# A change to a kernel

A Trainium2 kernel in raw Bass. Each change is traced through the code before it is run; then its result is given, and at the end why.

## The inputs

From the reference program:

~~~python
D_MODEL = 1024
BATCH = 1
SEQ = 1024
DEPTH = 1
N_MEM = 256
A_HEADS = 4
A_HEAD_DIM = 64
A_V_DIM = 2 * A_HEAD_DIM
B_GROUPS = ((128, 1), (512, 4), (2048, 16))
B_HEADS_PER_GROUP = 4
B_HEAD_DIM = 128
C_HEADS = 4
C_HEAD_DIM = 128
N_BRANCHES = 3
BRANCH_WIDTH = 512
D_FF = -(-8 * D_MODEL // (3 * 256)) * 256
Q_BLOCK = 128
EPS = 1e-6
ALIBI_MAX_BIAS = 8.0
A_QK_COLS = A_HEADS * 2 * A_HEAD_DIM
A_V_COLS = A_HEADS * A_V_DIM
B_COLS = len(B_GROUPS) * B_HEADS_PER_GROUP * B_HEAD_DIM
C_Q_COLS = C_HEADS * C_HEAD_DIM
IN_SIZES = (A_QK_COLS, A_QK_COLS, A_V_COLS, B_COLS, B_COLS, B_COLS, C_Q_COLS)
D_IN = sum(IN_SIZES)
DEPTH_2 = 2
MEM_LEN = 256
HEAD_DIM = 64
N_MIX_HEADS = D_MODEL // HEAD_DIM
N_MEM_HEADS = 4
N_TOK_HEADS = N_MIX_HEADS - N_MEM_HEADS
TOK_WIDTH = N_TOK_HEADS * HEAD_DIM
MEM_WIDTH = N_MEM_HEADS * HEAD_DIM
MIX_WIDTH = TOK_WIDTH + MEM_WIDTH
Q_LORA = 384
KV_LORA = 256
QK_NOPE = 64
QK_ROPE = 32
V_DIM = HEAD_DIM
QK_DIM = QK_NOPE + QK_ROPE
CONV_W = 4
def setup_inputs(seed=0):
    out = dict(first_inputs(seed))
    for name, value in second_inputs(seed + 1).items():
        if name != "x":
            out[name + "_2"] = value
    return out
def setup_inputs(seed=0):
    import zlib
    import numpy as np
    out = dict(_drawn_inputs(seed))
    spreads = {}
    factors = {'norm_mix': 3.367,
     'b_gate': 8.0,
     'a_q_norm': 5.952,
     'a_k_norm': 6.366,
     'a_lambda_k1': 8.0,
     'a_lambda_q2': 8.0,
     'a_subln': 6.578,
     'b_q_norm': 8.0,
     'b_k_norm': 8.0,
     'mem_norm': 8.0,
     'c_q_norm': 8.0,
     'c_k_norm': 8.0,
     'norm_ffn': 3.95,
     'mem_2': 3.108,
     'mla_q_norm_2': 8.0,
     'mla_w_uq_2': 2.713,
     'mla_kv_norm_2': 8.0,
     'lru_conv_b_2': 6.271,
     'lru_b_rgate_2': 64.0,
     'lru_b_igate_2': 64.0,
     'w_mem_kv_2': 2.995,
     'ln_g_2': 3.972,
     'ln_b_2': 3.506}
    for name, (base, spread) in spreads.items():
        noise = np.random.default_rng([zlib.crc32(name.encode()), seed]).standard_normal(out[name].shape)
        drawn = base * np.exp(spread * noise) if base else spread * noise
        out[name] = __import__('jax').numpy.asarray(drawn.astype(out[name].dtype))
    for name, factor in factors.items():
        out[name] = (out[name] * factor).astype(out[name].dtype)
    return out
~~~

## The kernel

This version passes the check below. Parts that the changes do not touch are left out, as marked.

~~~python
import math
from contextlib import ExitStack
import numpy as np
import concourse.bass as bass
from concourse import mybir
from concourse.alu_op_type import AluOpType as ALU
F = mybir.dt.float32
R = mybir.dt.float32r
I32 = mybir.dt.int32
ACT = mybir.ActivationFunctionType
AX = mybir.AxisListType
T = 1024
EPS = 1e-6
LAMBDA_INIT = 0.8 - 0.6 * math.exp(-0.3 * 0)
ALPHA = 4.0 ** 0.25
NEG = -1e30
A_TAB = 385
B_TAB = (772, 384, 384)
GATE_ORDER = (0, 2, 1)
# ... lines 20 to 25 stand in the diff
def weight_plan():
    plan, extra = [], {}
    def add(*parts):
        plan.append(list(parts))
    for c in range(4):
# ... lines 31 to 42 left out
            add(("w_in", 0, 8, [(1536 + o, 128), (3072 + o, 128)]))
        add(("w_in", 0, 8, [(4608 + (4 + j) * 128, 128), (4608 + (8 + j) * 128, 128)]))
        if j % 2 == 0:
            add(("w_in", 0, 8, [(4608 + j * 128, 256)]))
    for g in GATE_ORDER:
# ... lines 48 to 55 stand in the diff
        for f in range(f0, f0 + nf):
            add(("w_ffn_gate", 0, 8, [(f * 128, 128)]), ("w_ffn_up", 0, 8, [(f * 128, 128)]))
        for c in range(2):
            add(("w_ffn_down", f0 * 128, nf, [(512 * c, 512)]))
        f0 += nf
# ... lines 61 to 72 left out
    for c in range(4):
        if c >= 2:
            extra[len(plan)] = c - 2
        add(("w_out_2", c % 2 * 512, 4, [(c // 2 * 512, 512)]))
# ... lines 77 to 80 left out
    for c in range(4):
        if c >= 2:
            extra[len(plan)] = c - 2
        add(("w_out_2", 1024 + c % 2 * 512, 4, [(c // 2 * 512, 512)]))
    return plan, extra
# ... lines 86 to 103 left out
        self.full, self.read, self.before = (filled, use), (drained, use), (drained, use - 1)
# ... lines 105 to 113 left out
class Slots:
    def __init__(self, bufs):
        self.bufs, self.free, self.i = bufs, [[] for _ in bufs], 0
    def take(self):
        i = self.i
        self.i = (i + 1) % len(self.bufs)
        return i, self.bufs[i], flat(self.free[i])
def flat(*signals):
    out = []
    for s in signals:
        if isinstance(s, list):
            out += flat(*s)
        elif s is not None:
            out.append(s)
    return out
# ... lines 129 to 145 left out
def build(nc, d):
    plan, extra = weight_plan()
    sizes = [sum(part_size(p) for p in parts) for parts in plan]
# ... lines 149 to 152 left out
    with ctx:
        sems, counted = {}, {}
        def semaphore(name):
# ... lines 156 to 165 left out
        KB = 1024
# ... lines 167 to 171 left out
        assert 512 + 4 * NCOL + 4 * 448 <= 7 * KB, NCOL
# ... lines 173 to 178 left out
        whi = [at(f"whi{i}", [2048], R, SPL + 16 * KB * i) for i in range(2)]
        wlo = [at(f"wlo{i}", [2048], R, SPL + 16 * KB * i + 8 * KB) for i in range(2)]
        hhi = at("hhi", [8, T], R, H)
        hlo = at("hlo", [8, T], R, H + 32 * KB)
        def rest(name, shape, dtype, off):
            n = 4 * int(np.prod(shape))
            assert REST + off + n <= END, (name, REST + off + n - END)
            return at(name, shape, dtype, REST + off)
        every = [(ctx.enter_context(nc.psum_tensor(f"ps{i}", [128, 512], F)), semaphore(f"filled{i}"),
                  semaphore(f"drained{i}"), [0]) for i in range(8)]
# ... lines 189 to 199 left out
        def load(name, dst, src, *after):
            r = Rec()
            r.dst, r.src, r.after, r.landed = dst, src, flat(*after), signal("ld_" + name, 16)
            emit("load", r)
            return r.landed
        def store(name, dst, src, *after):
            r = Rec()
            r.dst, r.src, r.after, r.landed = dst, src, flat(*after), signal("st_" + name, 16)
            emit("store", r)
            return r.landed
        ws = {"loaded": 0, "split": 0, "used": 0}
        raw_free, spl_free, spl_done = [[], []], [[], []], {}
        ring, n = {}, 0
        for i in range(len(plan)):
# ... lines 214 to 220 stand in the diff
            if i >= len(plan):
                return
            ws["loaded"] += 1
            r = Rec()
            r.buf, r.n, r.raw_free = i % 2, sizes[i], flat(raw_free[i % 2])
            r.src = d["W"][starts[i]:starts[i + 1]].rearrange("(p n) -> p n", p=128)
            r.landed = signal(f"raw{i % 2}", 16)
            emit("w_load", r)
        def bufs_of(i):
# ... lines 230 to 242 stand in the diff
                cut = slice(o, min(o + step, n))
                r.raw, r.hi, r.lo, r.free = raw[b][:, cut], h[:, cut], l[:, cut], free
                r.loaded = (semaphore(f"raw{b}"), 16 * (i // 2 + 1))
                r.by_pool = by_pool
                if by_pool:
                    r.lo_done = signal("w_pool")
                else:
                    r.hi_done, r.lo_done = signal("w_hi"), signal("w_lo")
                spl_done[i] = r.lo_done
                emit("w_split", r)
                if o + step >= n:
                    raw_free[b] = [r.lo_done]
                    w_load()
            for o in range(0, n, step):
                w_todo.append((i, lambda o=o: part(o)))
            if w_eager[0]:
                w_pump(i)
        def w_pump(chunk=-1):
            if w_todo and chunk < 0:
# ... lines 262 to 272 stand in the diff
            def __init__(self):
                self.i = ws["used"]
                ws["used"] += 1
                if self.i == 0:
                    w_split()
                w_pump(self.i)
                self.split = spl_done[self.i]
                self.bufs = bufs_of(self.i)
            def part(self, j):
                o = sum(part_size(p) for p in plan[self.i][:j])
                p = plan[self.i][j]
                n = part_size(p)
                return tuple(w[:, o:o + n].rearrange("p (k c) -> p k c", k=p[2]) for w in self.bufs)
            def done(self, full):
                if self.i in ring:
                    spl_free[ring[self.i]] = [full]
                    w_split()
# ... lines 290 to 299 left out
        def split_half(src, scale, k, hf, *free):
            r = Rec()
            cut = sl(512 * hf, 512)
            r.src, r.hi, r.lo, r.scale = src[:, k, cut], hhi[:, k, cut], hlo[:, k, cut], scale
            r.free = flat(*free)
# ... lines 305 to 307 left out
        def mm3(place, out, lhs, rhs, nk, split, *operands, last=True, blocks=None, start=True, stop=True):
# ... lines 309 to 311 left out
            r.split, r.operands = split, flat(*operands)
# ... lines 313 to 316 left out
        def stat(n):
            if st_n[0] + n > 384:
                st_n[0] = 0
            o = st_n[0]
            st_n[0] += n
            return stats[:, o:o + n]
# ... lines 323 to 329 left out
        t_ident = load("ident", ident[:, :], d["ident"])
        t_hn = signal("half_set")
        emit("half_neg")
        def rstd(r, ss, n, summed):
            r.ss, r.ss_n, r.summed, r.rstd = ss, n, summed, signal("rstd")
        def row_sq(r):
            r.summed = signal("row_squared")
            rstd(r, r.ss, r.n, r.summed)
# ... lines 338 to 341 left out
        def row_T(src, t, ready, dst=None, unmix=False):
# ... lines 343 to 347 left out
            nk = src.shape[-1] // 128
            for q0 in range(0, nk, 4):
                nb = min(4, nk - q0)
                r = Rec()
                r.src, r.nb, r.ready, r.place = src[:, q0 * 128:(q0 + nb) * 128], nb, flat(ready), TB.take()
                r.hi, r.lo = hi_t[:, q0:q0 + nb, cut], lo_t[:, q0:q0 + nb, cut]
# ... lines 354 to 360 left out
        mhi = rest("mhi", [8, 256], R, 48 * KB)
        mlo = rest("mlo", [8, 256], R, 56 * KB)
        min_ = [rest(f"min{i}", [T], F, (64 + 4 * i) * KB) for i in range(2)]
        gbm = rest("gbm", [T], F, 72 * KB)
        t_m = [load(f"mem{t}", min_[t][:, :], d["mem"][t * 128:(t + 1) * 128, :]) for t in range(2)]
        t_gbm = load("gbm", gbm[:, :], d["mem_norm_b"])
        w_load()
        t_cols = load("cols", cols[:, :], d["cols"])
        t_x = {t: load(f"x{t}", xin[t][:, :], mixed_rows(d["x"], t)) for t in range(2)}
        t_gb1 = load("gb1", gb1[:, :], d["norm_mix_b"])
        w_load()
        t_x.update({t: load(f"x{t}", xin[t][:, :], mixed_rows(d["x"], t)) for t in range(2, 8)})
        mT = []
        def m_row(t):
            r = Rec()
            r.src, r.junk, r.ss, r.n, r.loaded = min_[t][:, :], sq[:, :], stat(1), T, [t_m[t]]
# ... lines 377 to 385 left out
        w_split()
# ... lines 387 to 391 left out
        def x_row(t):
            r = Rec()
            r.src, r.junk, r.ss, r.n, r.loaded = xin[t][:, :], sq[:, :], stat(1), T, [t_x[t]]
# ... lines 395 to 406 left out
        junk = rest("junk", [64], F, 88 * KB + 512)
# ... lines 408 to 410 left out
        def tok_groups(ch, part, ntok, nk, pair, width, evac, *ready, row_ready=None):
            w = ch.part(part)
            for t in range(ntok):
                p = DB.take()
                mm3(p, p.ps[:, 0:width], views(pair, sl(t * 128, 128)), views(w, slice(0, width)), nk,
                    ch.split, *ready, row_ready(t) if row_ready else None)
# ... lines 417 to 436 left out
        def qk_out(q):
            q.frees = [flat(free) for _, _, free in q.outs]
            emit("qk_out", q)
            q.done(q.turned.read)
        def qk_evac(t, place, dh, outs, done):
# ... lines 442 to 448 left out
            q.sq, q.nb, q.nb_free, q.sq_free = qk_sq[q.z], qk_n[q.z], flat(qk_n_free[q.z]), flat(qk_sq_free[q.z])
            q.scaled = None
            ss = stat(q.nseg)
# ... lines 452 to 455 left out
            rstd(q, ss, dh, signal("qk_summed"))
# ... lines 457 to 470 left out
        def evac(place, dsts, *free):
            r = Rec()
            r.place, r.dsts, r.free = place, dsts, flat(*free)
            emit("evac", r)
            return place.read
        class Att:
# ... lines 477 to 479 left out
            def scores(self, u):
# ... lines 481 to 484 left out
                u.qk_ready = flat(u.ready())
                for comp in u.comps:
                    np_ = len(comp.pieces)
                    mx = stat(np_)
                    o0 = o = comp.col
                    for p, (q, rhs, bias) in enumerate(comp.pieces):
# ... lines 491 to 500 left out
                    x.den = stat(1)
                    x.nm = mx if np_ == 1 else stat(1)
# ... lines 503 to 510 left out
            def combine(self, u):
                if len(u.comps) == 1:
                    return
                r = stat(2)
# ... lines 515 to 535 left out
            def values(self, u):
                u.v_place = self.ob.take()
                u.v_ready = flat(u.vready, u.v_at() if u.v_at else None)
# ... lines 539 to 637 left out
        t_tabA = {0: load("tabA0", atab[0][:, 0:4 * A_TAB], d["tabA"][0], mT[0].full, mT[1].full)}
# ... lines 639 to 685 left out
        bPT = [rest(f"bPT{i}", [1152], F, o) for i, o in enumerate((53 * KB + 512, 58 * KB, 73 * KB))]
# ... lines 687 to 713 left out
        def projV0(j):
# ... lines 715 to 724 left out
            for s in range(2):
                by_tok = bV0[s][:, :, :].rearrange("p x (s r) -> p r (x s)", r=4)
                for hf in range(2):
                    p = DB.take()
                    m = mm3(p, p.ps[:, :], views(w, sl(s * 128, 128)), views(hpair, sl(hf * 512, 512)), 8, ch.split)
# ... lines 730 to 753 left out
        t_tabA[1] = load("tabA1", atab[1][:, 0:4 * A_TAB], d["tabA"][1], c_free)
# ... lines 755 to 761 left out
        def next_table(h):
            if 1 <= h < 3:
                t_tabA[h + 1] = load(f"tabA{h + 1}", atab[(h + 1) % 2][:, 0:4 * A_TAB], d["tabA"][h + 1], a_units[8 * h - 1].exps)
# ... lines 765 to 767 left out
        for h in range(4):
            for qt in range(8):
                q, k, tb = aq[h % 2], ak[h % 2], atab[h % 2]
                res, at_ = key_order(qt)
                cut = slice(qt * 128, (qt + 1) * 128)
                comps = []
                for c in range(2):
                    half = slice(64 * c, 64 * c + 64)
                    pieces = []
                    for p in (0, 2):
                        step = at_[p + 1] - at_[p]
                        bias = tb[:, at_[p]:at_[p] + 2 * step].rearrange("p (g c) -> p g c", g=2)[:, :, 0:256]
                        pieces.append(([q[half, cut]] * 2, [k[half, 256 * x:256 * x + 256] for x in res[p:p + 2]], bias))
                    comps.append(comp(T * c, pieces))
                u = unit(comps, lambda h=h: [a_fin[h], t_tabA[h]], 64 ** -0.5, 8, 128,
                         [aV[:, 2 * x + y, (h % 2) * 128:(h % 2) * 128 + 128] for x in res for y in range(2)], post_norm, fin_T,
# ... lines 784 to 812 left out
        ohi = rest("ohi", [4, T], R, 48 * KB)
        olo = rest("olo", [4, T], R, 64 * KB)
        scr = Slots([rest(f"scr{i}", [512], F, (80 + 2 * i) * KB + 512) for i in range(4)])
        mix_done, mix_rows, gm = {}, {}, {"branch": None}
        def mix_split(hf, *ks):
            for k in ks:
                mix_rows[k, hf] = split_half(mix, 0.5, k, hf, mix_done[k, hf], gm["gate"])
        def gates():
            for g in GATE_ORDER:
                first = g == GATE_ORDER[0]
                def split_out():
                    for c in range(4):
                        r = Rec()
                        r.src, r.hi, r.lo = orw[:, c, :], ohi[:, c, :], olo[:, c, :]
                        r.free = flat(gm["load"], b_read, gm["branch"])
                        r.hi_done, r.lo_done = signal("out_hi"), signal("out_lo")
                        emit("out_split", r)
                    osp[:] = [r.lo_done]
                    if g != GATE_ORDER[-1]:
                        nxt = GATE_ORDER[GATE_ORDER.index(g) + 1]
                        gm["load"] = load(f"out{nxt}", orw[:, :, :], d["outs"][nxt], (t_outA, t_outB, t_outC)[nxt], osp)
# ... lines 834 to 836 left out
                for dd in range(8):
                    if first and dd == 1:
# ... lines 839 to 841 left out
                    for hf in range(2):
# ... lines 843 to 845 left out
                        mm3(r.gate, r.gate.ps[:, :], views(ch.part(0), slice(0, 128)), views(hpair, r.cut), 8, ch.split)
                        r.si, r.t, r.t_free = scr.take()
                        r.bias = hb_gate[:, g * 8 + dd:g * 8 + dd + 1]
# ... lines 849 to 852 left out
                    waiting.append((dd, ch, halves))
                    if first and dd == 0:
                        continue
                    end = g == GATE_ORDER[-1] and dd == 7
                    for dd_, ch, halves in waiting:
                        for hf, r in enumerate(halves):
# ... lines 859 to 861 left out
                            gm["branch"] = mm3(r.branch, r.branch.ps[:, :], views(ch.part(1), slice(0, 128)),
                                               views((ohi, olo), r.cut), 4, ch.split, osp)
                            r.mix, r.first, r.mix_free = mix[:, dd_, r.cut], first, flat(b_free) if first else []
                            r.mixed = r.branch.read if first else signal("mix_added")
                            emit("gate_mix", r)
                            scr.free[r.si] = [r.mixed]
# ... lines 868 to 873 stand in the diff
        attB = Att([x[:, :] for x in bE], [x[:, :] for x in bPT], [x[:, :] for x in bO], SB2, OB)
        for s_ in (attB.E, attB.PT, attB.O):
            s_.free = [list(a_done) for _ in s_.bufs]
        b_free = a_done
        btab_free = a_done
        boT_free = a_done
        for j in range(4):
            t_tab = load(f"tabB{j}", btab[:, :], d["tabB"][j], btab_free)
# ... lines 882 to 908 left out
            def fills():
# ... lines 910 to 915 left out
                else:
                    for i in range(4):
                        scr.free[i] = [b_fin[3], qk_n_free]
                    gm["load"] = load("out0", orw[:, :, :], d["outs"][0], t_outA, units[7].s_full)
# ... lines 920 to 929 left out
        b_read = [u.fin, u.v_full, u.exps[-1], u.s_full]
        b_free = [b_read, t_outB]
        TB = TB_TWO
        DB = DB_ALL
# ... lines 934 to 943 stand in the diff
                if j not in got:
                    got[j] = [Chunk(), Chunk()]
                return got[j]
            return [lambda: pair(0), lambda: pair(1)]
        def row_tiles(chunks, lhs, blocks, add, finish, by_block=False):
            w_eager[0] = True
            def some(t, p, cs_, todo, n):
                nk = 8 // len(cs_)
                for x, ch in enumerate(cs_):
                    got = [b for b in todo if b[1] // nk == x]
                    if got:
                        rhs = tuple((lambda k, w=w: w[:, k % nk, :]) for w in ch.part(0))
                        m = mm3(p, p.ps[:, :], lhs(t), rhs, 0, ch.split,
# ... lines 957 to 959 left out
            def numbered(t):
                return [(i, k, made) for i, (k, made) in enumerate(blocks(t))]
            for t0 in (0, 4):
                for j in range(2):
                    chs = chunks[j]
                    if by_block and not t0 and not j:
                        places = [DB.take() for t in range(4)]
                        n = len(blocks(0))
                        for i in range(n):
                            for t, p in enumerate(places):
                                some(t, p, chs(), numbered(t)[i:i + 1], n)
                        for t, p in enumerate(places):
# ... lines 972 to 985 left out
        def add_rows(name):
            def add(t, j, p):
                r = Rec()
                r.place, r.o, r.before = p, x1[:, t, j * 512:(j + 1) * 512], flat(x1_done[t])
                emit("row_add", r)
                x1_done[t] = p.read
            return add
        mix_split(0, 5, 6, 7)
# ... lines 994 to 1005 stand in the diff
            row_scale(r)
            yield
            p = row_T(xsf[t % 2][:, :], t, r.scaled)
            h_at[t], xsf_free[t % 2] = p.read, p.full
# ... lines 1010 to 1018 stand in the diff
            cut = slice(hf * 512, hf * 512 + 512)
            r.gate = DB.take()
            mm3(r.gate, r.gate.ps[:, :], views(ch.part(0), slice(0, 128)), views(hpair, cut), 8, ch.split, h_at[4 * hf + 3])
            tick()
            r.up = DB.take()
            m = mm3(r.up, r.up.ps[:, :], views(ch.part(1), slice(0, 128)), views(hpair, cut), 8, ch.split)
# ... lines 1025 to 1028 left out
            r.hi, r.lo = fh[:, cut], fl[:, cut]
# ... lines 1030 to 1034 left out
        for nf in FFN_PARTS:
            got = []
            if f0 == 0:
                chs, taken, made = [Chunk(), Chunk()], [strips.take(), strips.take()], [[], []]
                for hf in range(2):
                    for f in range(2):
                        m2 = f_half(chs[f], taken[f][1], taken[f][2], hf, made[f])
# ... lines 1042 to 1048 stand in the diff
                    ch = Chunk()
                    fi, pair, f_free = strips.take()
                    made = []
                    for hf in range(2):
                        m2 = f_half(ch, pair, f_free, hf, made)
# ... lines 1054 to 1060 left out
            def strips_of(t, got=got):
                return [(k, g[3][t // 4]) for k, g in enumerate(got)]
            f0 += nf
            if f0 < 22:
                add = add_rows("ffn")
                for c in range(2):
                    ch = Chunk()
                    for t in range(8):
                        p = DB.take()
                        m = mm3(p, p.ps[:, :], rows_of(t), views(ch.part(0), slice(0, 512)), nf, ch.split, blocks=strips_of(t))
                        add(t, c, p)
                    ch.done(m)
                for g in got:
                    strips.free[g[0]] = [m]
                if f0 == 18:
                    m2r = rest("m2r", [8, 256], F, 0)
                    t_m2 = load("mem2", m2r[:, :, :], d["mem2T"], m)
                continue
            x2_st, x2_last = {}, {}
            def x2_row(t):
                x2_st[t] = store("x2", mixed_rows(d["x2"], t), x1[:, t, :], x1_done[t])
                yield
                p = row_T(x1[:, t, :], t, x1_done[t], unmix=True)
                h_at[t], x2_last[t] = p.read, p.full
            m2l = rest("m2l", [8, 256], R, 0)
            m2h = rest("m2h", [8, 256], R, 8 * KB)
            m2_hi, m2_lo = signal("m2_hi"), signal("m2_lo")
            emit("m2_split")
            pairs_ = [[Chunk()], [Chunk()]]
            m = row_tiles([lambda: pairs_[0], lambda: pairs_[1]], rows_of, strips_of, add_rows("ffn"), x2_row)
        ffn_done = m
        w_eager[0] = True
        kv = [rest(f"kv{l}", [2, 2, 256], F, (72 + 4 * l) * KB) for l in range(2)]
        kv_tok = [None, None]
        def x2_free():
            return flat(x2_st[7], list(x2_last.values()))
        for l in range(2):
            ch = Chunk()
            for s in range(2):
                p = DB.take()
                m = mm3(p, p.ps[:, 0:256], views(ch.part(0), slice(s * 128, s * 128 + 128)), views((m2h, m2l), slice(0, 256)), 8,
                        ch.split, m2_lo)
# ... lines 1103 to 1108 left out
            drain(tok_groups(ch, 0, 2, 8, (m2h, m2l), 256, ev))
# ... lines 1110 to 1113 left out
        chi = rest("chi", [5, T], R, 32 * KB)
        clo = rest("clo", [5, T], R, 52 * KB)
# ... lines 1116 to 1123 left out
        scr_free = flat(scr.free)
        t_pos = load("pos", pos[:, :], d["pos"], scr_free)
        ang_done, t_rope = signal("angles"), signal("rope")
        rope_free = flat(ffn_done, scr_free)
        emit("rope")
        zt, z_last = {}, []
        def z_row(t):
            rr = []
            for o, n, name in ((0, 384, "q_norm"), (384, 256, "kv_norm")):
                r = Rec()
                r.src, r.junk, r.ss, r.n, r.loaded = z[:, t, o:o + n], jk[:, 0:n], stat(1), n, [zt[t]]
                row_sq(r)
                r.out, r.gain, r.free = r.src, col(name), []
# ... lines 1137 to 1156 left out
        for s in range(2):
            for hf in range(2):
                cut = slice(hf * 512, hf * 512 + 512)
                p = DB.take()
                m = mm3(p, p.ps[:, :], views(ch.part(0), slice(s * 128, s * 128 + 128)), views(hpair, cut), 8, ch.split)
# ... lines 1162 to 1168 left out
        def gate_half_strip(ch, s, w0, hf, *free):
# ... lines 1170 to 1172 left out
            m = mm3(r.place, r.place.ps[:, :], views(ch.part(0), slice(w0, w0 + 128)), views(hpair, cut), 8, ch.split)
            tick()
            r.o, r.free, r.tanh = gT[:, s, cut], flat(*free), signal("g_tanh")
# ... lines 1176 to 1186 left out
        def inh(name, shape, dtype, off):
            assert off + 4 * int(np.prod(shape)) <= 64 * KB
# ... lines 1189 to 1198 left out
        for q0 in (0, 4):
            r = Rec()
            r.q0, r.place, r.free, r.rotated = q0, TB.take(), flat(h_free), kr_done
# ... lines 1202 to 1204 left out
        t_tabM = load("tabM", tabM[:, :], d["tabM"], r.place.full)
# ... lines 1206 to 1208 left out
        def fin_mul(self, u):
            u.f_place = TB.take()
            u.g_ready = flat(g_tok[u.strip])
# ... lines 1212 to 1236 left out
        def set_q(p):
            return flat(h_free, pairs[p - 2][-1].s_full if p >= 2 else None)
        def set_v(p):
            return flat(h_free, pairs[p - 2][-1].v_full if p >= 2 else n_done)
# ... lines 1241 to 1244 left out
        def proj(p):
# ... lines 1246 to 1249 left out
            for t0 in range(0, 8, 2):
                b = DB.take()
                for t in (t0, t0 + 1):
                    mm3(b, b.ps[:, (t - t0) * 192:(t - t0) * 192 + 192], views(qpair, sl(t * 128, 128)),
                        views(ch.part(0), slice(0, 192)), 3, ch.split, c_ready[0], last=t > t0)
# ... lines 1255 to 1259 left out
            for hf in range(2):
                cut = slice(hf * 512, hf * 512 + 512)
                b = DB.take()
                m = mm3(b, b.ps[:, :], views(ch.part(1), slice(0, 128)), views(cpair, cut), 2, ch.split)
                evac(b, [(mkT[z_][s][0:64, cut], b.ps[64 * s:64 * s + 64, :]) for s in range(2)], set_q(p))
                yield
            for t0 in range(0, 8 if p % 2 == 0 else 0, 2):
                b = DB.take()
                for t in (t0, t0 + 1):
                    m = mm3(b, b.ps[:, (t - t0) * 256:(t - t0 + 1) * 256], views(cpair, sl(t * 128, 128)),
                            views(ch.part(2), slice(0, 256)), 2, ch.split, last=t > t0)
# ... lines 1271 to 1275 left out
            for s in range(2):
                for t0 in (0, 4):
                    q = Rec()
                    q.place, q.rotated, q.free = DB.take(), r.done, set_q(p)
                    q.src = [mq[:, t0 + j, s * 96:s * 96 + 96] for j in range(4)]
# ... lines 1281 to 1316 left out
        y_rows = {}
        def y_split(hf, ks, free_of):
            for k in ks:
                y_rows[k, hf] = split_half(gT, 0.5 / ALPHA, k, hf, free_of(k))
        m_steps = attM.steps(us, lag_t=2, fill=fills_m(), fill_n=1, lag_v=2)
        for i, _ in enumerate(m_steps):
            if i - len(us) in (0, 1, 2):
                y_split(0, [i - len(us)], lambda k: [pairs[k][-1].fin, us[-1].s_full, pairs[4][-1].v_full, q_turned[0]])
        c_dead = us[-1].v_full
        m_fin = us[-1].fin
        w_eager[0] = False
# ... lines 1328 to 1341 stand in the diff
                if j == 0:
                    sums[t] = stat(2)
                r.place, r.o, r.sum, r.before = p, res[:, t, j * 512:(j + 1) * 512], sums[t][:, j:j + 1], t_res[t]
# ... lines 1345 to 1351 stand in the diff
                rstd(r, stat(1), T, signal("ln_squared"))
                emit("ln_stats", r)
                yield
                r.done = signal("ln_row")
# ... lines 1356 to 1358 left out
            return row_tiles(chunks, lambda t: views(hpair, sl(t * 128, 128)), lambda t: [(k, y_rows[k, t // 4]) for k in order],
                             add, ln_row, True)
        x1b = rest("x1b", [8, T], F, 32 * KB)
        t_rx2 = {t: load(f"x2b{t}", x1b[:, t, :], d["x2"][t * 128:(t + 1) * 128, :], x2_free(), c_dead) for t in range(8)}
# ... lines 1363 to 1376 left out
        for hf in range(2):
            cut = slice(hf * 512, hf * 512 + 512)
            for s in range(2):
                p = DB.take()
                mq_last = mm3(p, p.ps[:, :], views(chq.part(0), sl(s * 128, 128)), views(hpair, cut), 8, chq.split,
# ... lines 1382 to 1384 left out
            if hf:
                chq.done(mq_last)
                assert not pend
# ... lines 1388 to 1392 left out
        free1 = flat(h1_st[7], list(h1_last.values()))
        up = rest("up", [1028], F, 32 * KB)
        xc, rg, ig, av, tv, hs, gg = [rest(n, [T], F, 36 * KB + 256 + 4 * KB * i)
                                      for i, n in enumerate(("xc", "rg", "ig", "av", "tv", "hs", "gg"))]
        lw = rest("lw", [6, 2, 128], F, 64 * KB + 512)
        lz = rest("lz", [6, 6], F, 88 * KB)
        t_lw = load("lruw", lw[:, :, :, :], d["lruw"], free1, ln_tok[7])
        t_kv1b = load("kv1b", kv[0][:, :, :, :], d["kv1"], t_kv1, c_dead)
        lru_free = flat(free1, ln_tok[7])
# ... lines 1402 to 1405 left out
        lPT = [rest(f"lPT{i}", [256], F, o * KB) for i, o in enumerate((71, 87))]
        lO = [rest(f"lO{i}", [128], F, o) for i, o in enumerate((70 * KB + 512, 88 * KB + 256))]
# ... lines 1408 to 1414 left out
        def dense_half(ch, part, hf):
            p = DB.take()
            m = mm3(p, p.ps[:, :], views(ch.part(part), slice(0, 128)), views(hpair, sl(hf * 512, 512)), 8, ch.split)
# ... lines 1418 to 1434 left out
        for s in range(6):
# ... lines 1436 to 1438 left out
            for hf in range(2):
                r = Rec()
                r.place, m = dense_half(ch, 0, hf)
                r.dst, r.free = up[:, 3 + hf * 512:515 + hf * 512], flat(t_pad, free1)
# ... lines 1443 to 1450 left out
            prev = flat(g_tok[s - 1] if s else free1)
# ... lines 1452 to 1461 left out
            for gi, (dst, bias) in enumerate(((rg, ex), (ig, zq))):
# ... lines 1463 to 1482 left out
        l_dead = flat(mem_us[-1].v_full, m_fin, mem_us[-1].s_full)
        DB = DB_ALL
        t_rh1 = {t: load(f"h1b{t}", x1b[:, t, :], d["h1"][:, t, :], h1_st[7], l_dead) for t in range(8)}
# ... lines 1486 to 1495 left out
        def _(e):
            w = Waits(e, None)
            for kind, r in work:
                if kind == "w_load":
                    w.wait_each(r.raw_free)
                    e.dma_start(raw[r.buf][:, 0:r.n], r.src).then_inc(r.landed[0], 16)
                elif kind in ("load", "store"):
                    w.wait_each(r.after)
                    e.dma_start(r.dst, r.src).then_inc(r.landed[0], 16)
# ... lines 1505 to 1507 left out
        def _(e):
# ... lines 1509 to 1520 left out
            def turn(place, blocks, rows=128):
                for j, b in enumerate(blocks):
                    x = e.transpose(place.ps[0:rows, j * 128:(j + 1) * 128], b, ident[:, :])
                return x
            for kind, r in work:
                if kind == "mm3":
                    w.wait_ge(*r.place.before)
                    w.wait_ge(*r.split)
# ... lines 1529 to 1532 left out
                elif kind == "row_T":
# ... lines 1534 to 1536 left out
                    turn(r.place, [r.src[:, j * 128:(j + 1) * 128] for j in range(r.nb)]).then_inc(r.place.full[0], 1)
# ... lines 1538 to 1545 left out
                elif kind == "score":
                    w.wait_ge(*r.place.before)
                    w.wait_each(r.u.qk_ready)
                    qs, ks = (r.q, r.rhs) if isinstance(r.q, list) else ([r.q], [r.rhs])
                    o = 0
                    for q, k in zip(qs, ks):
# ... lines 1552 to 1575 left out
                elif kind == "mq_turn":
                    w.wait_ge(*r.place.before)
                    w.wait_ge(*r.rotated)
                    turn(r.place, r.src, 96).then_inc(r.place.full[0], 1)
# ... lines 1580 to 1585 left out
        def _(e):
            w = Waits(e, semaphore("act_step"))
            for kind, r in work:
                if kind == "w_split" and not r.by_pool:
                    w.wait_ge(*w.last)
                    w.wait_ge(*r.loaded)
                    w.wait_each(r.free)
                    e.activation(r.hi, r.raw, ACT.Copy).then_inc(w.sig(r.hi_done), 1)
                elif kind == "row_sq":
                    w.wait_ge(*w.last)
                    w.wait_each(r.loaded)
                    e.activation(r.junk, r.src, ACT.Square, accum_out=r.ss).then_inc(w.sig(r.summed), 1)
                elif kind == "row_T":
# ... lines 1599 to 1601 left out
                    e.activation(r.hi, pv, ACT.Copy).then_inc(w.sig(r.hi_done), 1)
# ... lines 1603 to 1611 left out
                elif kind == "qk_out":
                    w.wait_ge(*r.turned.full)
                    w.wait_ge(*t_cols)
                    for x, (dst, gain, _) in enumerate(r.outs):
# ... lines 1616 to 1620 left out
                elif kind == "evac":
                    w.wait_ge(*r.place.full)
                    w.wait_each(r.free)
                    for x, (dst, src) in enumerate(r.dsts):
# ... lines 1625 to 1642 left out
                elif kind == "post_norm":
# ... lines 1644 to 1647 left out
                    e.activation(r.o, r.v_place.ps[:, 0:128], ACT.Square, scale=r.r0, accum_out=r.ss).then_inc(w.sig(r.summed), 1)
# ... lines 1649 to 1657 left out
                elif kind == "out_split":
                    w.wait_ge(*w.last)
                    w.wait_each(r.free)
                    e.activation(r.hi, r.src, ACT.Copy).then_inc(w.sig(r.hi_done), 1)
# ... lines 1662 to 1666 left out
                elif kind == "rows_split":
                    w.wait_ge(*w.last)
                    w.wait_each(r.free)
                    e.activation(r.hi, r.src, ACT.Copy, scale=r.scale).then_inc(w.sig(r.hi_done), 1)
                elif kind == "silu":
# ... lines 1672 to 1678 left out
                    e.activation(r.hi, r.t[:, :], ACT.Copy, scale=0.5).then_inc(w.sig(r.hi_done), 1)
                elif kind == "m2_split":
                    w.wait_ge(*w.last)
                    w.wait_ge(*t_m2)
                    e.activation(m2h[:, :, :], m2r[:, :, :], ACT.Copy).then_inc(w.sig(m2_hi), 1)
# ... lines 1684 to 1707 left out
                elif kind == "ln_stats":
# ... lines 1709 to 1711 left out
                    e.activation(lsq[:, :], r.r, ACT.Square, bias=r.sum0, accum_out=r.ss).then_inc(w.sig(r.summed), 1)
# ... lines 1713 to 1733 left out
        def _(e):
# ... lines 1735 to 1738 left out
            def lo_of(r, src):
                e.tensor_tensor(r.lo, src, r.hi.bitcast(F), ALU.subtract).then_inc(w.sig(r.lo_done), 1)
# ... lines 1741 to 1794 left out
            for kind, r in work:
# ... lines 1796 to 1799 left out
                elif kind == "row_scale":
# ... lines 1801 to 1803 left out
                    e.scalar_tensor_tensor(r.out, r.src, r.ss, r.gain, ALU.mult, ALU.mult).then_inc(w.sig(r.scaled), 1)
                elif kind == "row_T":
# ... lines 1806 to 1808 left out
                    e.tensor_tensor(r.lo, pv, r.hi.bitcast(F), ALU.subtract).then_inc(w.sig(r.place.read), 1)
# ... lines 1810 to 1828 left out
                elif kind == "qk_sq":
                    w.wait_ge(*w.last)
                    w.wait_ge(*r.squared)
                    e.tensor_reduce(r.ss, r.sq.rearrange("p (s c) -> p s c", c=r.dh), AX.X, ALU.add).then_inc(w.sig(r.summed), 1)
# ... lines 1833 to 1838 left out
                elif kind == "score":
                    u = r.u
                    src, out = r.place.ps[:, 0:r.n], r.out
# ... lines 1842 to 1846 left out
                    else:
                        w.wait_each(u.btok)
                        if isinstance(r.q, list):
                            src, out = [a.rearrange("p (g c) -> p g c", g=len(r.q)) for a in (src, out)]
# ... lines 1851 to 1882 left out
                elif kind == "post_norm":
                    w.wait_ge(*w.last)
                    w.wait_ge(*r.rstd)
                    e.tensor_scalar(r.o, r.v_place.ps[:, 0:128], r.r0, r.ss, ALU.mult, ALU.mult).then_inc(w.sig(r.v_place.read), 1)
# ... lines 1887 to 1923 left out
                elif kind == "m2_split":
                    w.wait_ge(*w.last)
                    w.wait_ge(*m2_hi)
                    e.tensor_tensor(m2l[:, :, :], m2r[:, :, :], m2h[:, :, :].bitcast(F), ALU.subtract).then_inc(w.sig(m2_lo), 1)
# ... lines 1928 to 1956 left out
                elif kind == "ln_stats":
# ... lines 1958 to 1960 left out
                    w.wait_each(r.loaded)
                    w.wait_each(r.free)
                    inner(lambda: e.scalar_tensor_tensor(lcen[:, :], r.r, r.sum0, r.g, ALU.add, ALU.mult))
                elif kind == "ln_apply":
                    w.wait_ge(*r.rstd)
                    w.wait_ge(*w.last)
                    e.scalar_tensor_tensor(r.r, lcen[:, :], r.ss, r.b, ALU.mult, ALU.add).then_inc(w.sig(r.done), 1)
# ... lines 1968 to 1993 left out
        def _(e):
            w = Waits(e, semaphore("pool_step"))
            for kind, r in work:
                if kind == "half_neg":
                    e.memset(half_neg, -0.5).then_inc(w.sig(t_hn), 1)
                elif kind == "w_split" and r.by_pool:
                    w.wait_ge(*w.last)
                    w.wait_ge(*r.loaded)
                    w.wait_each(r.free)
                    e.tensor_copy(r.hi, r.raw).then_inc(w.inner(), 1)
                    w.wait_ge(*w.last)
                    e.tensor_tensor(r.lo, r.raw, r.hi.bitcast(F), ALU.subtract).then_inc(w.sig(r.lo_done), 1)
                elif kind in ("row_sq", "qk_sq", "post_norm", "ln_stats"):
# ... lines 2007 to 2009 left out
                    e.tensor_scalar(r.ss, r.ss, 1.0 / r.ss_n, EPS, ALU.mult, ALU.add).then_inc(w.inner(), 1)
                    w.wait_ge(*w.last)
                    w.wait_ge(*t_hn)
                    e.tensor_tensor(r.ss, r.ss, half_neg[:, 0:n], ALU.pow).then_inc(w.sig(r.rstd), 1)
# ... lines 2014 to 2017 left out
def tables():
# ... lines 2019 to 2024 left out
    for j in range(4):
        row = []
        for g in range(3):
            c = np.arange(B_TAB[g])[None, :]
            if g == 0:
                dd = c - 131 - 4 * p
                ok = np.abs(dd) <= 64
            else:
                sub = c - 128 - p
                dd = 4 * sub
# ... lines 2035 to 2097 left out
~~~

## The check

Each version is built for the chip and then run in the instruction-level simulator with its race detector on. The run must end, and the outputs must be finite and agree with the reference within bounds. A version can fail by a data race, a semaphore race, a deadlock, NaN or inf, wrong values, a read of memory that it has not written, or a refusal by the build. The simulator fills memory that was never written with NaN and refuses most reads of bytes that still belong to an earlier tile.

## Change 1, to the kernel above

~~~diff
--- before.py
+++ after.py
@@ -20,6 +20,7 @@
 SPLIT_PARTS = 2
 POOL_PARTS = 4
 POOL_FROM = 5
+POOL_ROWS = (("w_out_2", 1024), ("w_out_2", 1536))
 POOL_SPLITS = ("w_in", "mla_w_uq_2", "lru_w_in_2")
 FFN_PARTS = (2, 4, 4, 4, 4, 4)
 TWO_PI_PARTS = (6.28125, 0.0019340515136718750, 1.2556351e-06)
@@ -48,8 +49,8 @@
         for d in range(8):
             add(("w_gate", 0, 8, [(g * 1024 + d * 128, 128)]), ("w_branch", g * 512, 4, [(d * 128, 128)]))
     for c in range(4):
-        if c >= 2:
-            extra[len(plan)] = c - 2
+        if c % 2:
+            extra[len(plan)] = c // 2
         add(("w_out", c % 2 * 512, 4, [(c // 2 * 512, 512)]))
     f0 = 0
     for nf in FFN_PARTS:
@@ -214,7 +215,7 @@
             if i not in extra:
                 ring[i] = n % 2
                 n += 1
-        extra_bufs, extra_free = [], []
+        extra_bufs, extra_free = [None, None], [[], []]
         w_todo, w_eager = [], [False]
         def w_load():
             i = ws["loaded"]
@@ -230,13 +231,13 @@
             return extra_bufs[extra[i]] if i in extra else (whi[ring[i]], wlo[ring[i]])
         def w_split():
             i = ws["split"]
-            if i >= len(plan) or (i in extra and not extra_bufs):
+            if i >= len(plan) or (i in extra and not extra_bufs[extra[i]]):
                 return
             ws["split"] += 1
             b, n = i % 2, sizes[i]
-            free = flat(extra_free) if i in extra else flat(spl_free[ring[i]])
+            free = flat(extra_free[extra[i]]) if i in extra else flat(spl_free[ring[i]])
             h, l = bufs_of(i)
-            by_pool = i >= POOL_FROM and plan[i][0][0] in POOL_SPLITS
+            by_pool = i >= POOL_FROM and plan[i][0][0] in POOL_SPLITS or plan[i][0][:2] in POOL_ROWS
             step = -(-n // (POOL_PARTS if by_pool else SPLIT_PARTS) // 32) * 32
             def part(o):
                 r = Rec()
@@ -262,11 +263,10 @@
                 w_todo.pop(0)[1]()
             while w_todo and w_todo[0][0] <= chunk:
                 w_todo.pop(0)[1]()
-        def open_extra(name, offs, *free):
-            extra_bufs[:] = [(rest(f"xhi_{name}{i}", [2048], R, o), rest(f"xlo_{name}{i}", [2048], R, o + 8 * KB))
-                             for i, o in enumerate(offs)]
-            extra_free[:] = flat(*free)
-            w_split()
+        def open_extra(name, x, hi, lo, *free):
+            extra_bufs[x] = (rest(f"xhi_{name}{x}", [2048], R, hi), rest(f"xlo_{name}{x}", [2048], R, lo))
+            extra_free[x] = flat(*free)
+            assert extra[ws["split"]] == x
             w_split()
             w_pump(ws["split"])
         class Chunk:
@@ -868,6 +868,8 @@
                             mix_done[dd_, hf] = r.mixed
                         ch.done(gm["branch"])
                     waiting = []
+                    if g == GATE_ORDER[-1] and dd == 6:
+                        open_extra("w_out", 0, 0, 8 * KB, osp)
         osp = []
         gate_gen = gates()
         TB = TB_THREE
@@ -934,10 +936,6 @@
         drain(gate_gen)
         x1 = rest("x1", [8, T], F, 48 * KB)
         t_x1 = {t: load(f"xb{t}", x1[:, t, :], mixed_rows(d["x"], t), osp, gm["branch"]) for t in range(8)}
-        gbf = rest("gbf", [T], F, 0)
-        xsf = [rest(f"xsf{i}", [T], F, (4 + 4 * i) * KB) for i in range(2)]
-        sqf = rest("sqf", [T], F, 12 * KB)
-        t_gbf = load("gbf", gbf[:, :], d["norm_ffn_b"], osp)
         def four_chunks():
             got = {}
             def pair(j):
@@ -994,12 +992,17 @@
         chunks = four_chunks()
         chunks[0]()
         mix_split(1, *range(8))
-        open_extra("w_out", (16 * KB, 32 * KB), [mix_rows[k, hf] for k in range(8) for hf in range(2)])
+        open_extra("w_out", 1, 16 * KB, 24 * KB, [mix_rows[k, hf] for k in range(4) for hf in range(2)])
+        mix_read = [mix_rows[k, hf] for k in range(4, 8) for hf in range(2)]
+        gbf = rest("gbf", [T], F, 32 * KB)
+        xsf = [rest(f"xsf{i}", [T], F, (36 + 4 * i) * KB) for i in range(2)]
+        sqf = rest("sqf", [T], F, 44 * KB)
+        t_gbf = load("gbf", gbf[:, :], d["norm_ffn_b"], mix_read)
         x1_done, h_at = dict(t_x1), {}
         xsf_free = [None, None]
         def norm_row(t):
             r = Rec()
-            r.src, r.junk, r.ss, r.n, r.loaded = x1[:, t, :], sqf[:, :], stat(1), T, flat(x1_done[t], osp)
+            r.src, r.junk, r.ss, r.n, r.loaded = x1[:, t, :], sqf[:, :], stat(1), T, flat(x1_done[t], mix_read)
             row_sq(r)
             yield
             r.out, r.gain, r.free = xsf[t % 2][:, :], gbf[:, :], flat(t_gbf, xsf_free[t % 2])
@@ -1010,9 +1013,8 @@
         x_last = row_tiles(chunks, lambda t: views(hpair, sl(t * 128, 128)),
                            lambda t: [(k, mix_rows[k, t // 4]) for k in range(8)], add_rows("x1"), norm_row, True)
         strips = Slots([(rest(f"fhi{i}", [T], R, 8 * i * KB), rest(f"flo{i}", [T], R, (8 * i + 4) * KB)) for i in range(6)])
-        for i in range(2, 6):
+        for i in range(4):
             strips.free[i] = [x_last]
-        strips.i = 2
         def f_half(ch, strip, f_free, hf, made):
             fh, fl = strip
             r = Rec()
@@ -1042,7 +1044,7 @@
                         if hf:
                             chs[f].done(m2)
                 got = [(taken[f][0], *taken[f][1], made[f]) for f in range(2)]
-                for i in range(2):
+                for i in range(4, 6):
                     strips.free[i] = flat(h_at[7], xsf_free)
             else:
                 for f in range(nf):
@@ -1328,14 +1330,16 @@
         DB = DB_ALL
         lng = rest("lng", [T], F, 64 * KB)
         lnb = rest("lnb", [T], F, 68 * KB)
-        lsq = rest("lsq", [T], F, 76 * KB)
-        lcen = rest("lcen", [T], F, 80 * KB)
+        lsq = rest("lsq", [T], F, 16 * KB)
+        lcen = rest("lcen", [T], F, 20 * KB)
         def out_ln(layer, res, t_res, order, free, after):
             t_g = load(f"lng{layer}", lng[:, :], d["ln_g_b"][layer], free)
             t_b = load(f"lnb{layer}", lnb[:, :], d["ln_b_b"][layer], free)
             chunks = four_chunks()
             chunks[0]()
-            open_extra(f"ln{layer}", (0, 16 * KB), [y_rows[k, hf] for k in range(8) for hf in range(2)])
+            read = lambda *ks: [y_rows[k, hf] for k in ks for hf in range(2)]
+            open_extra(f"ln{layer}", 0, 0, 8 * KB, read(0, 1, 2, 3))
+            open_extra(f"ln{layer}", 1, 24 * KB, 76 * KB, read(6, 7), free)
             sums = {}
             def add(t, j, p):
                 r = Rec()
@@ -1345,7 +1349,7 @@
                 emit("ln_add", r)
             def ln_row(t):
                 r = Rec()
-                r.r, r.sum0, r.sum1, r.free = res[:, t, :], sums[t][:, 0:1], sums[t][:, 1:2], flat(free)
+                r.r, r.sum0, r.sum1, r.free = res[:, t, :], sums[t][:, 0:1], sums[t][:, 1:2], read(4, 5)
                 r.mean = signal("ln_mean")
                 r.g, r.b = lng[:, :], lnb[:, :]
                 r.loaded = [t_g, t_b]
~~~

### Trace

1. Hunks in order.
- `POOL_ROWS` is added, naming `w_out_2` rows 1024 and 1536.
- The `w_out` plan makes c=1 extra 0 and c=3 extra 1, so the `whi`/`wlo` ring now serves c=0 and c=2.
- `extra_bufs` and `extra_free` become per-index lists.
- `w_split` tests and frees by index, and `by_pool` gets an `or`.
- `open_extra` opens one buffer, splits one chunk and asserts its index.
- Gates open extra 0 at REST 0..16 KB after dd 6 of the last branch.
- `gbf`, `xsf` and `sqf` move from 0..16 KB to 32..48 KB, with `mix_read` as their wait. Extra 1 of `w_out` is at 16..32 KB.
- Strips: frees go to slots 0..3, `strips.i = 2` is removed, and the late frees move to slots 4 and 5.
- `lsq`/`lcen` move to 16..24 KB, and the layer-norm extras go to 0..16, 24..32 and 76..84 KB.

2. Does the assertion in `open_extra` hold at dd 6? Let G be the plan index of the last gate chunk (dd 7). Splits run two chunks ahead through `done`. The `done` of G-1 (dd 6) splits G+1, which is `w_out` c=0. The pointer is then G+2, which is c=1, and `extra` gives 0. The `done` of G splits G+3 (c=2, ring). The pointer is then G+4 (c=3, extra 1), matching `open_extra("w_out", 1, ...)`. No `done` falls between, since `chunks[0]()` only constructs c=0 and c=1. Both assertions hold.

3. Are the ring slots consistent? With G-1 in a and G in b, c=0 takes a, c=2 takes b, and the first two FFN chunks take a and b. Each split waits for the mm3 of the chunk two ring places earlier through `spl_free[ring[self.i]] = [full]`. `raw` parity still goes by plan index, and `w_load` follows each finished split. Nothing cyclic appears: the c=1 split waits for `osp` and its raw load, and both come from work emitted earlier.

4. Is 0..16 KB free for extra 0? Previously `gbf` was loaded there with `osp` as its wait, and `osp[:] = [r.lo_done]` is the last subtraction that reads `orw`. The last branch has no reload, because that is guarded by `g != GATE_ORDER[-1]`. The address of `orw` itself is in lines left out. Under that layout the wait covers the new weights.

5. Are the `mix` rows handled? The old extras at 16..48 KB waited for all `mix_rows`, consistent with `mix` [8, 1024] fp32 there, 4 KB per k. Rows 0..3 occupy 16..32 KB and extra 1 waits for exactly those. `gbf` at 32..36, `xsf` at 36..44 and `sqf` at 44..48 lie on rows 4..7. `t_gbf` waits for `mix_read`, `sqf` has `mix_read` in `r.loaded`, and `xsf` waits for `t_gbf`. These close.

6. Pool splits: `plan[i][0][:2]` is a tuple such as `("w_out_2", 1024)`, so membership works. n = 2048 gives a step of 512 and four parts. The Pool copy and subtraction touch only SBUF tensors, which is legal.

7. Strips. Slot i spans 8i..8i+8 KB, by `8 * i * KB` and `(8 * i + 4) * KB`. Who holds each slot, with `take` advancing modulo 6 and now starting from 0? `FFN_PARTS = (2, 4, 4, 4, 4, 4)`:
- part 0: 0, 1
- part 1: 2, 3, 4, 5
- part 2: 0, 1, 2, 3
- part 3: 4, 5, 0, 1
- part 4: 2, 3, 4, 5
- part 5: 0, 1, 2, 3

From the old start at 2 the sequence was 2,3 / 4,5,0,1 / 2,3,4,5 / 0,1,2,3 / 4,5,0,1 / 2,3,4,5. Part 5 therefore left slots 0 and 1 idle.

8. The early frees: slots 0..3 wait for `x_last`, which covers both extras because matmuls complete in program order. Slots 4 and 5 get `h_at[7], xsf_free` before part 1 takes them. The start of the FFN is sound.

9. Who else uses 0..16 KB near the end of the FFN? After part 4, `f0 += nf` gives 18, and `if f0 == 18:` makes `m2r = rest("m2r", [8, 256], F, 0)`: 2048 words, 8 KB, at 0..8 KB. It is loaded by `load("mem2", m2r[:, :, :], d["mem2T"], m)`, where m is part 4's last matmul. These bytes are exactly `fhi0` (0..4) and `flo0` (4..8).

10. Follow part 5's first strip. `strips.take()` returns slot 0, whose free list is `strips.free[g[0]] = [m]` from part 3. The silu step then has ScalarE write `r.hi` = `fh[:, cut]` and writes `fl` as its low half. Does anything make these writes wait for `t_m2`? The only printed wait on it is in `m2_split` (`w.wait_ge(*t_m2)`), emitted after all part 5 strips. The part 5 matmuls follow m on TensorE, but the DMA also only starts after m. Its landing and the strip writes are therefore concurrent. Sharing a queue with weight loads gives no help either: the Trainium skill's DMA page says two DMAs are not ordered by queue, only by the completion semaphore. The mem2 DMA write to 0..8 KB and the strip 0 writes are unordered.

11. The damage continues. `emit("m2_split")` comes before the last `row_tiles`, which reads slots 0..3. `m2h` at 8..16 KB is on strip 1 and `m2l` at 0..8 KB is on strip 0. ScalarE writes `m2h` after `w.last` and `t_m2` only, and DVE writes `m2l` after `m2_hi`. Neither waits for the final FFN matmuls that read those strips. That is a second race, and the x2 rows would be wrong as well.

12. Remaining places. In `out_ln` the pointer is c=2 then c=3, so both assertions hold. The `gT` rows map as 0..3 to 0..16 KB, 4 and 5 to `lsq`/`lcen`, and 6 and 7 to 24..32 KB. The old `lsq`/`lcen` area at 76..84 KB is taken by `xlo` with `free` added. ScalarE's wait for `r.free` in `ln_stats` is in lines left out, while DVE's is printed. The largest offset, 84 KB, is below others already in use.

13. Weighing: the build-time assertions hold, and spaces stay within offsets already used. The first fault met is the rotated strip sequence against the fixed `m2r` address. It is certain on every schedule, since no semaphore orders the mem2 load with part 5's strip 0. Wrong values would follow, but the race detector should report the overlap first. The forecast is a data race between the mem2 DMA and the FFN strip accesses.

Verdict before the run: it fails with a data race (chance of passing: 3 in 100).

### Result

The version failed with a data race.

~~~text
RaceCondition: Single-core race (core 0)
WRITE(fhi0_154) without proper synchronization with prior op WRITE(m2r_166) that updates s_ld_mem2 to 16, but this WRITE only waited on s_ld_mem2 >= 0. The prior op is SDMA packets on HWDGE queue of SP (qSPDynamicHW) engines 0,1,2,3,4,5,6,7,8,9,10,11,12,13,14,15 (#139 on engine 0).
Prior Instruction I-529 :  SP DMACopy wait:S[s_filled1]>=144 out=[dt.float32@m2r_166_set:[[2048, 128], [1, 2048]]] in=[dt.float32@in_mem2T_set:[[2048, 128], [1, 2048]]] queue=qSPDynamicHW mode=Copy oob_is_err=True cce_op=AluOpType.bypass single_packet=False ant_dge_precooked=True  update:S[s_ld_mem2]+=16
Current Instruction I-25033 : ACT Activation wait:S[s_drained3]>=154 out=[dt.float32r@fhi0_154_set:[[1024, 128], [1, 512]]] in=[dt.float32@scr0_141_set:[[512, 128], [1, 512]], 0, 0.5, 0] func=ActivationFunctionType.Copy  update:S[s_f_hi]++1
~~~

## Trying a fix

Steps 9 to 11 found this: the SP load of `m2r` (I-529, `s_ld_mem2` to 16) races the ACT write of `fhi0` (I-25033, waiting only on `s_drained3`). Removing `strips.i = 2` set it off. Restoring it leaves slots 0 and 1 idle in part 5.

~~~diff
--- before.py
+++ after.py
@@ -1016,4 +1016,5 @@
         for i in range(4):
             strips.free[i] = [x_last]
+        strips.i = 2
         def f_half(ch, strip, f_free, hf, made):
             fh, fl = strip
~~~

Part 5 then takes slots 2 to 5, so 0..16 KB is idle once part 4's last matmul has run, which covers `m2r`, `m2l` and `m2h`. Part 0 takes slots 2 and 3 behind `x_last`; part 1 takes 4 and 5 after their late frees are set. No space changes. The main risk is a hidden fault in `out_ln`, where later writers in left-out lines may meet `lsq` or `lcen` at 16..24 KB. Chance of passing: 66 in 100.

The patched version passed the check.

The run confirms that restoring `strips.i = 2` removes the reported race and that no later fault shows; the patched version was not run on a chip. The patch cures the fault: it takes back one line of the change, adds no wait, and keeps the new buffers and frees. The feared clash at `lsq` or `lcen` did not appear.

## Why change 1 failed

The deciding rule is in the Trainium skill's DMA page: an engine's later access is ordered behind a DMA's write by a wait for the DMA's full completion count, taken by that engine or by something that it waits for. Before the change the strip writes needed no such wait, because the last part left the slots under the memory tensors idle.

A chip would compute with wrong data. A late DMA overwrites strip data. An early one is overwritten by the strip, so `m2_split` splits wrong values.

The trace in hindsight. The forecast was right. Steps 7, 9 and 10 decided it, and they hold.

Steps 4, 5 and 12 rest on the addresses of `orw`, `mix` and `gT`, which stand in lines left out, and step 12 left ScalarE's wait on `r.free` open. The patched version keeps these placements and passes, which settles those doubts as far as the simulator checks.

The second race of step 11, `m2h` and `m2l` against the last strip readers, was not reported, as the run stopped at the first. The patched version keeps the last part's strips off slots 0 and 1, so it does not have that race.

To carry over. When a change alters where a rotating set of buffers starts, how many it has or how often it is taken from, rerun the whole rotation to its last user. Then check every tensor placed at a fixed offset on the slots that used to be idle at that time.
